# A change to a kernel

A Trainium2 kernel in raw Bass. Each change is traced through the code before it is run; then its result is given, and at the end why.

## The inputs

From the reference program:

~~~python
D_MODEL = 1024
BATCH = 1
SEQ = 512
DEPTH = 2
BLOCK = 128
NORM_EPS = 1e-6
SWA_WINDOW = 128
SWA_HEADS = 4
SWA_KV_HEADS = 2
SWA_HEAD_DIM = 64
CONV_WIDTH = 256
CONV_K = 3
MLA_HEADS = 4
MLA_Q_RANK = 256
MLA_KV_RANK = 128
MLA_NOPE_DIM = 64
MLA_ROPE_DIM = 32
MLA_V_DIM = 64
ROPE_THETA = 10000.0
SB_HEADS = 4
SB_HEAD_DIM = 64
GROUP_WIDTH = 256
N_GROUPS = 4
D_MIX = GROUP_WIDTH * N_GROUPS
A_Q = SWA_HEADS * SWA_HEAD_DIM
A_KV = SWA_KV_HEADS * SWA_HEAD_DIM
SB_W = SB_HEADS * SB_HEAD_DIM
IN_SIZES = (A_Q, A_KV, A_KV,
            CONV_WIDTH, CONV_WIDTH, CONV_WIDTH,
            MLA_Q_RANK, MLA_KV_RANK, MLA_ROPE_DIM,
            SB_W, SB_W, SB_W,
            D_MIX)
D_IN = int(sum(IN_SIZES))
SPLIT_IDX = [int(v) for v in np.cumsum(IN_SIZES)[:-1]]
GRID_W = 64
CTX_LEN = 256
HEAD_DIM = 64
ATTN_W = D_MODEL // 2
N_Q_HEADS = ATTN_W // HEAD_DIM
N_KV_HEADS = max(1, N_Q_HEADS // 4)
GQA_GROUP = N_Q_HEADS // N_KV_HEADS
KV_W = N_KV_HEADS * HEAD_DIM
Q0 = 0
def setup_inputs(seed=0):
    out = dict(first_inputs(seed))
    for name, value in second_inputs(seed + 1).items():
        if name != "x":
            out[name + "_2"] = value
    return out
def setup_inputs(seed=0):
    import zlib
    import numpy as np
    out = dict(_drawn_inputs(seed))
    spreads = {}
    factors = {'attn_sinks': 5.289,
     'conv_b': 8.0,
     'mla_q_norm': 5.051,
     'mla_kv_norm': 3.468,
     'ctx_2': 3.787,
     'g_pre_mix_2': 4.657,
     'g_post_mix_2': 4.634,
     'g_pre_ffn_2': 3.259,
     'g_post_ffn_2': 4.749,
     'g_q_2': 8.0,
     'g_k_2': 8.0,
     'b_hy_conv_2': 8.0,
     'hy_b1_2': 8.0,
     'hy_fr1_2': 8.0,
     'hy_b2_2': 7.226,
     'hy_fr2_2': 8.0,
     'b_ffn_conv_2': 8.0}
    for name, (base, spread) in spreads.items():
        noise = np.random.default_rng([zlib.crc32(name.encode()), seed]).standard_normal(out[name].shape)
        drawn = base * np.exp(spread * noise) if base else spread * noise
        out[name] = jnp.asarray(drawn.astype(out[name].dtype))
    for name, factor in factors.items():
        out[name] = (out[name] * factor).astype(out[name].dtype)
    return out
~~~

## The kernel

This version passes the check below. Parts that the changes do not touch are left out, as marked.

~~~python
from contextlib import ExitStack
import concourse.bass as bass
from concourse import mybir
from concourse.alu_op_type import AluOpType as ALU
F32 = mybir.dt.float32
I32 = mybir.dt.int32
F32R = mybir.dt.float32r
ACT = mybir.ActivationFunctionType
AX_X = mybir.AxisListType.X
P = 128
D = 1024
SBUF0 = 1152
# ... lines 13 to 16 left out
T = 512
NT = T // P
A_H, A_D = 4, 64
M_H, M_N, M_R = 4, 64, 32
M_K = M_N + M_R
AQ, AK, AV, CQ, CKV, DQ, DK, DV, BB, BC, BX, GATE = 0, 2, 3, 4, 6, 7, 9, 11, 13, 15, 17, 19
KRC = 27
NH = 28
R1 = 4
W1N = NH + KD
SLOT_TO_H = [AQ, AQ + 1, AK, AV, CQ, CQ + 1, CKV, KRC] + list(range(DQ, KRC))
RM, MODN = 2, 48
MODF, MODH = MODN // DEPTH, 16 // DEPTH
MODR = MODF + MODH
P_PRE, P_POST, P_GRP, P_CW, P_CB, P_GCQ, P_GCKV, P_SINK, NP1 = 0, 8, 16, 24, 30, 32, 34, 35, 39
C_ONES, C_ID, C_END = 0, 128, 804
C_NTRI, C_NONE, C_CAUS, C_PREV, C_SWAP, C_FREQ = 256, 384, 512, 640, 768, 800
C_BD, C_SW2, C_FD, C_END2 = 256, 384, 512, 768
R2 = 4
LC = 256
Q_H, KV_H, H_D = 8, 2, 64
FK = 22
W2N = 14 + KD + 2 * FK + FK
(P_GPM, P_GPOM, P_GPF, P_GPOF, P_GQ, P_GK, P_HCW, P_HCB, P_B1, P_FR1, P_B2, P_FR2, P_HB,
 P_FCW, P_FCB, P_W1, P_W2, P_W3, NP2) = (
    0, 8, 16, 24, 32, 33, 34, 52, 58, 59, 60, 61, 62, 64, 196, 240, 304, 368, 880)
FSTART = 1
INV_2PI = 0.15915494309189535
MAGIC = 12582912.0
TP_A, TP_B, TP_C = 6.28125, 0.0019340515136718750, 1.2556659146e-06
PI = 3.14159274
HALF_PI = 1.5707963267948966
class Link:
    def __init__(self, eng, sem, base):
        self.eng, self.sem, self.base, self.n = eng, sem, base, 0
    def __call__(self, ins):
        ins.then_inc(self.sem, 1)
        self.n += 1
        self.eng.wait_ge(self.sem, self.base + self.n)
LINK_DVE1 = 93
PER1 = dict(
    params=16, w_hi=W1N, w_lo_a=W1N, w_lo_b=W1N, x_squared=KD, x_summed=1, sum_read=8, rstd_ready=8, xs_ready=KD,
    xh_ready=KD, xl_a=4, xl_b=4, yh_ready=KD, yl_a=4, yl_b=4, mod_used=2 * MODN // DEPTH + MODH, mods_ready=2,
    acc_ready=36, acc0_free=18, acc1_free=18, lat_up=8, kr_ready=1, lat_squared=3, lat_summed=2, lat_ready=3,
    qc_in=4, kvc_in=4, swap_ready=5, rot_ready=5, kr_copied=4,
    vt_ready=6, vt_copied=6, sc_ready=32, negmax=32, p_exp=32, p_norm=32, pt_ready=32, pt_copied=32,
    o_ready=16, o_copied=16, z_ready=8, z_ln=8, sp_done=8, sp_summed=4, wz_ready=8, a_exp=8,
    sbo_ready=2, sbo_copied=2, conv_done=2, y_squared=8, y_summed=4, y_normed=8,
    gate_sig=8, gate_mul=8, y_ready=8, z_squared=KD, z_added=KD - 2, z_summed=1, zn_ready=KD // 2, x_updated_a=4, x_updated_b=4,
    link_act=32, link_dve=LINK_DVE1,
)
START = dict(x_updated_a=4, x_updated_b=4, sum_read=1, acc0_free=1, acc1_free=1, rot_ready=1, acc_ready=1, mod_used=1, z_added=1,
             w_lo_a=R1, w_lo_b=R1)
def counts2(blocks, queries_ctx):
    tiles = Q_H * blocks
    return dict(
        w2_hi=W2N, w2_lo_a=W2N, w2_lo_b=W2N, xh2=16, yh2=8, yl2_a=4, yl2_b=4, gt2=FK, gh2=FK,
        loaded2=16, loaded_f=48, tables_f=32, tables_h=32, md_ready=1, x2_squared=16, x2_summed=2, sum2_read=9, rstd2=9,
        xs2=16, xl2=16, acc2=80, acc2_0_free=40, acc2_1_free=40, down_used=20,
        hn_squared=5, hn_summed=5, hn_normed=5, turn_ready=5, hn_turned=5, v2_ready=1, v2_copied=1,
# ... lines 77 to 87 stand in the diff
    acc2="acc_ready", sc2="sc_ready", neg2="negmax", pe2="p_exp", pn2="p_norm", pt2="pt_ready", pc2="pt_copied",
    o2="o_ready", oc2="o_copied", x2_updated_a="x_updated_a", x2_updated_b="x_updated_b")
def base2(name):
    one = SHARED.get(name)
    return START2.get(name, 0) + (DEPTH * PER1[one] + START.get(one, 0) if one else 0)
def freed(j):
    if j < 14:
        return "acc2", j + 1
    if j < 22:
        return "acc2", 20 + (j - 14) + 1
    if j < 22 + 2 * FK:
        return "acc2", 28 + (j - 22) + 1
    d = j - 22 - 2 * FK
    return ("acc2", 72 + 4) if d == 10 else ("down_used", d + 1 if d < 10 else d)
def ends_in(c):
    return [d for d in range(FK - 2) if c * FK <= 8 * d + 7 < (c + 1) * FK]
LATENT_BANKS = (3, 4, 5, 3, 4, 5, 3, 4)
def tiles1():
    swa = [("a", h, i) for i in range(NT) for h in (0, 3, 2, 1)]
    return swa + [("m", h, i) for i in range(NT) for h in range(M_H)]
def mods_before(r):
    return 2 * min(r, 16) + min(max(r - 16, 0), MODH) + 2 * max(r - 16 - MODH, 0)
def slot_of_mod(i):
    return 22 + 2 * i + 1 if i < FK else 22 + 2 * FK + DOWN_MODS[i - FK]
DOWN_MODS = sorted(list(range(20)) + [2, 5, 8, 11, 14, 17])
def build(nc, x_in, ctx_in, pos, w1, mla_w, p1, consts, consts2, cond, wmod, modp, w2, p2, tables, tabs_c, rope2, out):
    with ExitStack() as ctx:
        def sb(name, col, n, dt=F32):
            return nc.alloc_sbuf_tensor_at(name, [P, n], dt, offset=SBUF0 + 4 * col)
        ps_t = ctx.enter_context(nc.psum_tensor("banks", [P, 8 * 512], F32))
        ps = [ps_t[:, i * 512:(i + 1) * 512] for i in range(8)]
        names = list(PER1)
        sm = {n: ctx.enter_context(nc.semaphore(n)) for n in names}
        w_landed = [ctx.enter_context(nc.semaphore(f"w_landed{s}")) for s in range(R1)]
        mod_landed = [ctx.enter_context(nc.semaphore(f"mod_landed{s}")) for s in range(RM)]
        PC, PX = counts2(LC // P, True), counts2(NT, False)
        for name in ("w2_hi", "w2_lo_a", "w2_lo_b"):
            PC[name] = W2N + 2
        sm2 = {n: sm[SHARED[n]] if n in SHARED else ctx.enter_context(nc.semaphore(n)) for n in PX}
        KV1 = ("kv_loaded", "kv_md", "kv_squared", "kv_summed", "kv_rstd", "kv_xs", "kv_xh", "kv_xl", "kv_acc", "kv_taken",
               "kv_ksq", "kv_ksum", "kv_krstd", "kv_tr", "kv_done", "kv_link")
        sk = {n: ctx.enter_context(nc.semaphore(n)) for n in KV1}
        tables_u = [ctx.enter_context(nc.semaphore(f"tables_u{i}")) for i in range(2)]
        conv_left = [ctx.enter_context(nc.semaphore(f"conv_left{i}")) for i in range(2)]
        ctx_loaded = ctx.enter_context(nc.semaphore("ctx_loaded"))
        x_loaded = [ctx.enter_context(nc.semaphore(f"x_loaded{i}")) for i in range(2)]
        par_loaded = ctx.enter_context(nc.semaphore("par_loaded"))
        masks_ready = ctx.enter_context(nc.semaphore("masks_ready"))
        consts_loaded = ctx.enter_context(nc.semaphore("consts_loaded"))
        cond_loaded = ctx.enter_context(nc.semaphore("cond_loaded"))
        waits_passed = ctx.enter_context(nc.semaphore("waits_passed"))
        small_set = ctx.enter_context(nc.semaphore("small_set"))
        rope_ready = ctx.enter_context(nc.semaphore("rope_ready"))
        link_rope = ctx.enter_context(nc.semaphore("link_rope"))
        sin_in = ctx.enter_context(nc.semaphore("sin_in"))
        out_written = ctx.enter_context(nc.semaphore("out_written"))
        x_t = sb("x_t", 0, 4096)
        xh_t, xl_t = sb("xh_t", 4096, 4096, F32R), sb("xl_t", 8192, 4096, F32R)
        xw_t = sb("xw_t", 4096, 8192)
        big = sb("big", 12288, 28 * 512)
# ... lines 148 to 169 left out
        sp_ts = [sb("sp_even", 30720, 2560), big[:, 0:2560]]
        a_t = big[:, 6656:9216]
# ... lines 172 to 178 left out
        H = [big[:, c * 512:(c + 1) * 512] for c in range(28)]
        Y = [y_t[:, c * 512:(c + 1) * 512] for c in range(KD)]
# ... lines 181 to 190 left out
        half_scratch = big[:, 5632:6656]
# ... lines 192 to 221 left out
        def view2(is_ctx):
# ... lines 223 to 226 left out
            return dict(
                L=n, B=b, X=cut(big, KD, 8192) if is_ctx else X, XH=cut(xh_t, KD), XL=cut(xl_t, KD), Y=cut(y_t, KD), PX=cut(big, 8),
                H=cut(big, 28), UC=cut(big, 6, 8 * n), GH=cut(gh_t, FK), GL=cut(gl_t, FK), AG=cut(prob_t, 2), AV=cut(prob_t, 2, 1024),
                SG=cut(v3_t, 2), Z=(cut(y_t, KD), cut(qh_t if is_ctx else xw_t, KD)),
                ZSQ=(cut(big, KD), cut(kh_t, KD) if is_ctx else cut(xw_t, KD, 4096)), HF=[big[:, 14 * n + i * 512:14 * n + (i + 1) * 512] for i in range(b)],
                HP=[big[:, 18 * n + i * 256:18 * n + (i + 1) * 256] for i in range(b)],
                HM=[big[:, 20 * n + i * 256:20 * n + (i + 1) * 256] for i in range(b)],
                DEC=[big[:, 22 * n + i * 512:22 * n + (i + 1) * 512] for i in range(b)],
                ZT=big[0:33, 26 * n:27 * n], HABS=big[:, 26 * n:26 * n + 256], H12=big[0:64, 27 * n:28 * n],
                FG=[big[:, 14 * n + i * 512:14 * n + (i + 1) * 512] for i in range(b)],
                UT=[big[:, 26 * n + i * 256:26 * n + (i + 1) * 256] for i in range(b)],
                PM=[big[:, 14 * n + i * 1024:14 * n + (i + 1) * 1024] for i in range(b // 2)],
                UM=[big[:, 18 * n + i * 1024:18 * n + (i + 1) * 1024] for i in range(b // 2)],
                CROSS=[big[:, 22 * n + i * 1024:22 * n + (i + 1) * 1024] for i in range(b // 2)],
                SPEC=[m_t[:, 2048 + i * 1024:3072 + i * 1024] for i in range(b // 2)],
                TC=[TABC[:, i * h:(i + 1) * h] for i in range(b)], TS=[TABS[:, i * h:(i + 1) * h] for i in range(b)],
# ... lines 243 to 248 left out
                tiles=[(i, j, half) for i in range(b) for j in range(4) for half in range(2)],
# ... lines 250 to 252 left out
        def parity(t, b, blocks):
            odd, k = divmod(b, blocks // 2)
            return t.rearrange("p (t e) -> p e t", e=2)[:, odd, k * P:(k + 1) * P]
# ... lines 256 to 263 left out
            def at2(name, i):
                if not is_ctx and l == 0 and name in ("w2_hi", "w2_lo_a", "w2_lo_b") and 1 <= i <= 4:
                    i -= 2
                if not is_ctx and name == "loaded2":
                    i -= 16
                i += base2(name)
                return sm2[name], i if is_ctx else l * PX[name] + PC[name] + i
# ... lines 271 to 311 left out
        def _(sp):
# ... lines 313 to 355 left out
            sp.dma_start(big[:, 8192:10240].rearrange("p (c t) -> p c t", c=KD), ctx_in.rearrange("c p t -> p c t")).then_inc(ctx_loaded, 16)
            def loads2(is_ctx, l):
# ... lines 358 to 360 left out
                n, b, layer = v["L"], v["B"], 0 if is_ctx else l
# ... lines 362 to 380 left out
                sp.dma_start(big[:, 22 * n:22 * n + 512 * b], tab[6][:, 0:512 * b]).then_inc(sm2["loaded_f"], 16)
# ... lines 382 to 430 left out
        def _(pe):
# ... lines 432 to 438 left out
            with pe.Fori(0, DEPTH) as l:
# ... lines 440 to 541 left out
                def half_product(j, part):
                    acc, hi, lo = ps[j % 2], WH[j % 2], WL[j % 2]
                    if part == 0:
# ... lines 545 to 640 left out
                pieces = [(j, part) for j in range(16, NH) for part in range(2)]
# ... lines 642 to 711 left out
            def run2(is_ctx, l):
# ... lines 713 to 715 left out
                n, B, Y2, PX2, TC, TS = v["L"], v["B"], v["Y"], v["PX"], v["TC"], v["TS"]
                tiles = v["tiles"]
# ... lines 718 to 777 left out
                def filter_out():
# ... lines 779 to 781 left out
                    for b in range(B):
# ... lines 783 to 789 left out
                def spectrum(f):
# ... lines 791 to 794 left out
                    for e in (1, 0):
                        bank, half = ps[6 + e], range(e * B // 2, (e + 1) * B // 2)
# ... lines 797 to 803 left out
                def values2():
                    pe.wait_ge(*at2("flt_decayed", B))
                    pe.wait_ge(*at2("acc2_0_free", 1))
                    pe.sem_inc(waits_passed, 1)
                    for b in range(B):
                        mm = pe.transpose(ps[4][:, b * P:(b + 1) * P], PX2[0][:, b * P:(b + 1) * P], ident)
                    mm.then_inc(sm2["v2_ready"], 1)
                def fourier_in():
# ... lines 812 to 815 left out
                    pe.wait_ge(*at2("spec_copied", B // 2))
                    for b in range(B):
                        bank = ps[4 + b]
                        for i in range(2):
                            mm = pe.matmul(bank[:, i * 256:(i + 1) * 256], parity(PX2[6 + i], b, B), cst[:, C_FD:C_FD + 256],
                                           start=True, stop=True)
                        mm.then_inc(sm2["four_ready"], 1)
                between = {1: [lambda: filter_layer(0)], 3: [lambda: filter_layer(1), lambda: head_sum(0)],
# ... lines 824 to 826 left out
                           9: ([lambda: spectrum(1)] if B > 2 else []) + [filter_norm, lambda: head_turn(1)],
# ... lines 828 to 862 left out
                pe.wait_ge(*at2("four_copied", B))
                sum_begin(6)
                for i in range(2):
                    for e in (1, 0):
                        dst, half = ps[(7, 2)[i]][:, 0:n // 2] if e else acc(14 + i, n // 2), range(e * B // 2, (e + 1) * B // 2)
# ... lines 868 to 874 left out
                pairs = len(tiles) // 2
                HALF = [slice(0, 64), slice(64, 128)]
                def scores(p):
                    b, j, _ = tiles[2 * p]
                    if p == 0:
# ... lines 880 to 882 left out
                        pe.wait_ge(*at2("four_copied", B))
                    else:
                        pe.wait_ge(*at2("pe2", 2 * p))
                    for c0 in range(0, v["W"], 512):
                        c1 = min(c0 + 512, v["W"])
                        for half, r in enumerate(HALF):
                            o = 1536 + 1024 * half
                            mm = pe.matmul(ps_t[:, o + c0:o + c1], PX2[2 + j][r, b * P:(b + 1) * P], v["K"][r, c0:c1], start=True, stop=True)
                            if c1 == v["W"]:
                                mm.then_inc(sm2["sc2"], 1)
                def probs_t(i):
                    half = i % 2
                    pe.wait_ge(*at2("pn2", i + 1))
                    if i >= 2:
                        pe.wait_ge(*at2("pc2", i - 1))
# ... lines 898 to 907 left out
                    mm.then_inc(sm2["pt2"], 1)
                def values_p(p):
                    pe.wait_ge(*at2("pc2", 2 * p + 2))
# ... lines 911 to 915 left out
                            mm = pe.matmul(ps[0][r, 0:P], v["V"][k][:, r], v["PT"][half][:, k * P:(k + 1) * P], start=k == 0, stop=k == KB - 1)
                    mm.then_inc(sm2["o2"], 1)
                def fourier_out():
                    pe.wait_ge(*at2("acc2_0_free", 8))
                    pe.wait_ge(*at2("acc2_1_free", 8))
                    for i in range(2):
                        dst = acc(16 + i)
                        for k in range(2):
                            mm = pe.matmul(dst, par2[:, NP2 + k * 256 + i * P:NP2 + k * 256 + (i + 1) * P], PX2[6 + k], start=k == 0, stop=k == 1)
                        mm.then_inc(sm2["acc2"], 1)
                for p in range(pairs + 2):
                    if p < pairs:
                        scores(p)
                    if p == 0:
                        fourier_out()
                    if 0 <= p - 1 < pairs:
                        probs_t(2 * p - 2)
                        probs_t(2 * p - 1)
                    if 0 <= p - 2 < pairs:
                        values_p(p - 2)
                pe.wait_ge(*at2("u_ready", 2))
                for b in range(B):
                    bank = ps[3 + b % 2]
                    pe.wait_ge(*at2("ut_copied", b - 1)) if b >= 2 else pe.wait_ge(*at2("pe2", len(tiles)))
                    for i in range(2):
                        mm = pe.transpose(bank[:, i * P:(i + 1) * P], parity(v["UC"][2 + i], b, B), ident)
                    mm.then_inc(sm2["ut_ready"], 1)
                pe.wait_ge(*at2("ut_copied", B))
                for f in range(B // 2):
                    for e in (1, 0):
                        bank, half = ((ps[5], ps[6]), (ps[7], ps[2]))[f][e], range(e * B // 2, (e + 1) * B // 2)
                        for b in half:
                            pe.matmul(bank[:, 0:256], TC[b][:, f * P:(f + 1) * P], v["UT"][b], start=b == half[0], stop=b == half[-1])
                        for b in half:
                            mm = pe.matmul(bank[:, 256:512], TS[b][:, f * P:(f + 1) * P], v["UT"][b], start=b == half[0], stop=b == half[-1])
                        if e:
                            mm.then_inc(sm2["us_ready"], 1)
                    mm.then_inc(sm2["us_ready"], 1)
                pe.wait_ge(*at2("oc2", len(tiles) // 2))
                pe.wait_ge(tables_u[0 if is_ctx else 1], 32 if is_ctx else l * 32 + 32)
                accs = ps[0][:, 0:n], ps[1][:, 0:n]
                def high_pair(chunks):
                    for k in chunks:
                        pe.wait_ge(*at2("yh2", k + 1))
                        for q, dst in enumerate(accs):
                            pe.matmul(dst, WH[q][:, k * P:(k + 1) * P], v["XH"][k], start=k == 0, stop=False)
                            pe.matmul(dst, WL[q][:, k * P:(k + 1) * P], v["XH"][k], start=False, stop=False)
                def low_one(q, chunks):
                    for k in chunks:
                        pe.wait_ge(*at2(("yl2_a", "yl2_b")[k % 2], k // 2 + 1))
                        mm = pe.matmul(accs[q], WH[q][:, k * P:(k + 1) * P], v["XL"][k], start=False, stop=k == KD - 1)
                    return mm
                pe.wait_ge(*at2("acc2_0_free", 9))
                pe.wait_ge(*at2("acc2_1_free", 9))
                pe.wait_ge(*at2("w2_hi", 16))
                pe.wait_ge(*at2("w2_lo_a", 16))
                pe.wait_ge(*at2("w2_lo_b", 16))
                high_pair(range(6))
                outs = [(ps[3 + i][:, 0:n // 2], ps[5 + i][:, 0:n // 2]) for i in range(2)]
                for f in range(B // 2):
# ... lines 976 to 983 stand in the diff
                            pe.matmul(dst, v["UM"][f][:, o:o + P], v["IC"][f][:, cols], start=f == 0, stop=False)
                            mm = pe.matmul(dst, v["UM"][f][:, o + 256:o + 256 + P], v["IS"][f][:, cols], start=False, stop=f == B // 2 - 1)
                        if f == B // 2 - 1:
                            mm.then_inc(sm2["acc2"], 1)
                def z_sum(which):
                    sum_begin((6, 8)[which])
                    pe.wait_ge(*at2("z2_added", (KD - 2) * (which + 1)))
                    pe.matmul(ps[2][:, 0:n], ones, v["ZSQ"][which][0], start=True, stop=False)
                    pe.wait_ge(*at2("z2_squared", KD * (which + 1)))
                    pe.matmul(ps[2][:, 0:n], ones, v["ZSQ"][which][KD - 1], start=False, stop=True).then_inc(sm2["z2_summed"], 1)
                    if not (is_ctx and which):
                        fill(4 if is_ctx else 7)
                low_one(0, (1, 3, 5))
                low_one(1, (1, 3, 5))
                high_pair(range(6, KD))
                for q in range(2):
                    low_one(q, range(6, KD)).then_inc(sm2["acc2"], 1)
                for c in range(2, KD):
                    product3(20 + c, 14 + c)
                z_sum(0)
                sum_begin(7)
                for c in range(KD):
                    pe.wait_ge(*at2("x2_squared", 8 + c + 1))
                    mm = pe.matmul(ps[2][:, 0:n], ones, v["H"][c], start=c == 0, stop=c == KD - 1)
                mm.then_inc(sm2["x2_summed"], 1)
                fill(3 if is_ctx else 6)
                product_pair(28, 22, lambda k: at2("xh2", 8 + k + 1), lambda k: at2("xl2", 8 + k + 1))
                banks = (0, 1, 4, 5)
                for q in range(2, 4):
                    product3(28 + q, 22 + q, ps[banks[q]][:, 0:n])
                with pe.Fori(1, FK // 2) as g:
                    for q in range(4):
                        def later(name, i, step):
                            sem, val = at2(name, i)
                            pe.wait_ge(sem, g * step + val)
                        i, hi, lo, xh, xl = 28 + q, WH[q % 2], WL[q % 2], v["XH"], v["XL"]
                        later(f"acc2_{i % 2}_free", i // 2 - 1, 2)
                        later("w2_hi", 22 + q + 1, 4)
                        dst = ps[banks[q]][:, 0:n]
                        for k in range(KD):
                            pe.matmul(dst, hi[:, k * P:(k + 1) * P], xh[k], start=k == 0, stop=False)
                        later("w2_lo_a", 22 + q + 1, 4)
                        later("w2_lo_b", 22 + q + 1, 4)
                        for k in range(KD):
                            pe.matmul(dst, lo[:, k * P:(k + 1) * P], xh[k], start=False, stop=False)
                        for k in range(KD):
                            mm = pe.matmul(dst, hi[:, k * P:(k + 1) * P], xl[k], start=False, stop=k == KD - 1)
                        mm.then_inc(sm2["acc2"], 1)
                for c in range(KD):
                    dst = acc(72 + c)
                    k = 0
                    while k < FK:
                        t = c * FK + k
                        j, m = 22 + 2 * FK + t // 8, min(8 - t % 8, FK - k)
                        hi, lo = WH[j % 2], WL[j % 2]
                        if t % 8 == 0:
                            pe.wait_ge(*at2("w2_hi", j + 1))
                        for u in range(m):
                            o = (t % 8 + u) * P
# ... lines 1043 to 1067 left out
        def _(act):
# ... lines 1069 to 1251 left out
            def run2(is_ctx, l):
# ... lines 1253 to 1255 left out
                n, B, tiles, per = v["L"], v["B"], v["tiles"], PC if is_ctx else PX
# ... lines 1257 to 1353 left out
                def odd_copy(waits, src, dst):
                    act.wait_ge(*at2(*waits))
                    nc.scalar.activation(dst, src, ACT.Copy).then_inc(sm2["odd_copied"], 1)
# ... lines 1357 to 1359 left out
                between = {1: [lambda: filter_sin(0)], 2: [lambda: head_square(0)],
# ... lines 1361 to 1363 left out
                           7: [lambda: odd_copy(("spec_ready", 1), ps[7][:], v["SPEC"][0][:, 512:1024]), lambda: head_rstd(3)], 8: [lambda: head_rstd(4)],
                           9: [lambda: odd_copy(("spec_ready", 3), ps[7][:], v["SPEC"][1][:, 512:1024])] if B > 2 else []}
# ... lines 1366 to 1380 left out
                for i in range(2):
                    odd_copy(("four_ready", B + 1 + i), ps[(7, 2)[i]][:, 0:n // 2], v["PX"][6 + i][:, n // 2:n])
                for p in range(len(tiles) // 2 + 1):
                    if p < len(tiles) // 2:
                        for i in (2 * p, 2 * p + 1):
                            half = i % 2
                            act.wait_ge(*at2("neg2", i + 1))
                            if i >= 2:
                                act.wait_ge(*at2("pt2", i - 1))
                            nc.scalar.activation(v["PR"][half][:, 0:v["W"]], ps_t[:, 1536 + 1024 * half:1536 + 1024 * half + v["W"]], ACT.Exp,
                                                 bias=st_t[:, 32 + i:33 + i], accum_out=st_t[:, 64 + i:65 + i]).then_inc(sm2["pe2"], 1)
                    if p == 0:
                        take(16, v["Y"][4])
                    if p >= 1:
                        for t in (2 * p - 2, 2 * p - 1):
                            half = t % 2
                            act.wait_ge(*at2("pt2", t + 1))
# ... lines 1398 to 1400 left out
                            nc.scalar.activation(v["PT"][half][:, 0:w], ps[(7, 1)[half]][:, 0:w], ACT.Copy).then_inc(sm2["pc2"], 1)
                act.wait_ge(*at2("oc2", len(tiles) // 2))
                act.wait_ge(*at2("acc2_1_free", 9))
                for c in range(KD):
                    if c in (3, 4) and c - 3 < B // 2:
                        odd_copy(("us_ready", 2 * (c - 3) + 1), ps[(6, 2)[c - 3]][:], v["CROSS"][c - 3][:, 0:512])
                    if c >= 6:
                        act.wait_ge(*at2("hy_out", c - 5))
# ... lines 1409 to 1458 left out
        def _(dve):
# ... lines 1460 to 1480 left out
            for l in range(DEPTH):
# ... lines 1482 to 1484 left out
                def w_low(j):
                    dve.wait_ge(*at("w_hi", j + 1))
                    nc.vector.tensor_tensor(WL[j % 2][:, 512:1024], RING[j % R1][:, 512:1024], WH[j % 2][:, 512:1024].bitcast(F32),
                                            ALU.subtract).then_inc(sm["w_lo_b"], 1)
# ... lines 1489 to 1497 left out
                def x_low(sem_hi, sem_lo, src):
                    for c in range(1, KD, 2):
                        dve.wait_ge(*at(sem_hi, c + 1))
                        nc.vector.tensor_tensor(XL[c], src[c], XH[c].bitcast(F32), ALU.subtract).then_inc(sm[sem_lo], 1)
# ... lines 1502 to 1625 left out
                def y_low(c):
                    dve.wait_ge(*at("yh_ready", c + 1))
                    nc.vector.tensor_tensor(XL[c], Y[c], XH[c].bitcast(F32), ALU.subtract).then_inc(sm["yl_b"], 1)
# ... lines 1629 to 1714 left out
            def run2(is_ctx, l):
# ... lines 1716 to 1718 left out
                n, B, tiles, per = v["L"], v["B"], v["tiles"], PC if is_ctx else PX
# ... lines 1720 to 1736 left out
                def x_low(j):
                    dve.wait_ge(*after_ctx("w2_hi", W2N + j + 1))
                    nc.vector.tensor_tensor(WL[j][:, 512:1024], RING2[(W2N + j) % R2][:, 512:1024], WH[j][:, 512:1024].bitcast(F32),
                                            ALU.subtract).then_inc(sm2["w2_lo_b"], 1)
                def x_early(c):
# ... lines 1742 to 1745 left out
                    elif c in (5, 6):
                        for i in range(4 * c - 20, 4 * c - 16):
                            dve.wait_ge(*at_x("xh2", i + 1))
                            nc.vector.scalar_tensor_tensor(XL[i], HX[i], mdx[:, i:i + 1], XH[i].bitcast(F32), ALU.add, ALU.subtract).then_inc(sm2["xl2"], 1)
# ... lines 1750 to 1758 left out
                def kv_xl():
                    for c in range(KD):
                        dve.wait_ge(sk["kv_xh"], c + 1)
                        nc.vector.scalar_tensor_tensor(XNL[c], XN[c], md[:, SH1 + c:SH1 + c + 1], XNH[c].bitcast(F32),
                                                       ALU.add, ALU.subtract).then_inc(sk["kv_xl"], 1)
                def kv_low(j):
                    dve.wait_ge(*after_ctx("w2_hi", KV_AT + j + 1))
                    nc.vector.tensor_tensor(WL[j][:, 512:1024], RING2[(KV_AT + j) % R2][:, 512:1024], WH[j][:, 512:1024].bitcast(F32),
                                            ALU.subtract).then_inc(sm2["w2_lo_b"], 1)
# ... lines 1768 to 1772 left out
                def pre_norm(which, r, g, shift):
# ... lines 1774 to 1776 left out
                    for c in range(KD):
                        dve.wait_ge(*at2("xh2", 8 * which + c + 1))
                        nc.vector.scalar_tensor_tensor(v["XL"][c], v["H"][c], md[:, shift + c:shift + c + 1], v["XH"][c].bitcast(F32),
                                                       ALU.add, ALU.subtract).then_inc(sm2["xl2"], 1)
                def w_low(j):
                    dve.wait_ge(*at2("w2_hi", j + 1))
                    nc.vector.tensor_tensor(WL[j % 2][:, 512:1024], slot2(j)[:, 512:1024], WH[j % 2][:, 512:1024].bitcast(F32),
                                            ALU.subtract).then_inc(sm2["w2_lo_b"], 1)
# ... lines 1785 to 1806 left out
                def filter_decay():
                    for b in range(B):
                        dve.wait_ge(*at2("flt_h", b + 1))
                        nc.vector.tensor_tensor(v["HF"][b], ps[4 + b][:], v["DEC"][b], ALU.mult).then_inc(sm2["flt_decayed"], 1)
                    dve.wait_ge(*at2("flt_decayed", B))
                    for b in range(B):
                        nc.vector.tensor_tensor(v["HP"][b], v["HF"][b][:, 0:256], v["HF"][b][:, 256:512], ALU.add)
                        ins = nc.vector.tensor_tensor(v["HM"][b], v["HF"][b][:, 0:256], v["HF"][b][:, 256:512], ALU.subtract)
                    ins.then_inc(sm2["flt_sums"], 1)
                def filter_abs():
                    nc.vector.tensor_reduce(v["HABS"], big[:, 14 * n:14 * n + 512 * B].rearrange("p (g c) -> p c g", c=256), AX_X, ALU.add,
# ... lines 1818 to 1822 left out
                def spectrum(f):
                    dve.wait_ge(*at2("spec_ready", 2 * f + 2))
                    dve.wait_ge(*at2("odd_copied", f + 1))
                    odd = v["SPEC"][f][:, 512:1024]
                    nc.vector.tensor_tensor(v["SPEC"][f][:, 0:512], ps[6][:], odd, ALU.add)
                    nc.vector.tensor_tensor(odd, ps[6][:], odd, ALU.subtract).then_inc(sm2["spec_copied"], 1)
                def fourier(i):
                    dve.wait_ge(*at2("acc2", 14 + i + 1))
                    dve.wait_ge(*at2("odd_copied", B // 2 + i + 1))
                    even, odd = ps[i][:, 0:n // 2], v["PX"][6 + i][:, n // 2:n]
                    nc.vector.tensor_tensor(v["PX"][6 + i][:, 0:n // 2], even, odd, ALU.add)
                    nc.vector.tensor_tensor(odd, even, odd, ALU.subtract).then_inc(sm2[f"acc2_{i}_free"], 1)
# ... lines 1835 to 1850 left out
                def four_copy():
                    for b in range(B):
# ... lines 1853 to 1860 left out
                between = {1: [lambda: filter_arg(0)], 3: [lambda: filter_arg(1)], 4: [lambda: head_norm(0)],
                           5: [filter_decay, lambda: head_norm(1)], 6: [values2, lambda: head_norm(2)],
                           7: [lambda: spectrum(0), filter_abs, lambda: head_norm(3)], 8: [lambda: head_turn(0), lambda: head_norm(4)],
                           9: ([lambda: spectrum(1)] if B > 2 else []) + [filter_inv, lambda: head_turn(1)], 10: [lambda: head_turn(2)], 11: [four_copy, lambda: head_turn(3)],
                           12: [lambda: head_turn(4)]}
                if first:
                    between.update({1: [kv_xs, kv_xl], 2: [lambda: kv_low(0), all_gains, lambda: filter_arg(0)],
                                    3: [lambda: kv_low(1), lambda: w_low(4), lambda: w_low(5), lambda: filter_arg(1)],
                                    4: [kv_keep, lambda: head_norm(0)]})
                for j in range(14):
                    if j in (1, 3, 5, 7):
                        take(j, v["PX"][j])
                    if j >= 8:
                        conv_sides(j, (P_HCW + j - 8, P_HCW + 12 + j - 8), j - 8, v["UC"][j - 8])
                    if not (first and j in (2, 3)):
                        w_low(j + 2)
                    for step in between.get(j, []):
                        step()
                for i in range(2):
                    nc.vector.tensor_tensor(v["UC"][2 + i], v["UC"][2 + i], v["UC"][4 + i], ALU.mult).then_inc(sm2["u_ready"], 1)
                fourier(0)
                fourier(1)
                pairs = len(tiles) // 2
                def row_max(i):
                    dve.wait_ge(*at2("sc2", i + 1))
                    o = 1536 + 1024 * (i % 2)
                    nc.vector.tensor_reduce(st_t[:, 32 + i:33 + i], ps_t[:, o:o + v["W"]], AX_X, ALU.max, negate=True).then_inc(sm2["neg2"], 1)
                def probs(i):
                    dve.wait_ge(*at2("pe2", i + 1))
                    link(nc.vector.reciprocal(st_t[:, 96 + i:97 + i], st_t[:, 64 + i:65 + i]))
                    pr = v["PR"][i % 2][:, 0:v["W"]]
                    nc.vector.tensor_scalar(pr, pr, st_t[:, 96 + i:97 + i], None, ALU.mult).then_inc(sm2["pn2"], 1)
                def turned_tail(i):
                    half, p = i % 2, i // 2
                    dve.wait_ge(*at2("pt2", 2 * p + 2))
                    if p >= 1:
                        dve.wait_ge(*at2("o2", p))
                    nc.vector.tensor_copy(v["PT"][half][:, 512:v["W"]], ps[2][:, 256 * half:256 * half + v["W"] - 512]).then_inc(sm2["pd2"], 1)
                def outs(p):
                    b, j, _ = tiles[2 * p]
                    dve.wait_ge(*at2("o2", p + 1))
                    nc.vector.tensor_copy(v["Y"][j][:, b * P:(b + 1) * P], ps[0][:, 0:P]).then_inc(sm2["oc2"], 1)
                for p in range(pairs + 2):
                    if p < pairs:
                        row_max(2 * p)
                        row_max(2 * p + 1)
                        probs(2 * p)
                    if 0 <= p - 1 < pairs and v["W"] > 512:
                        turned_tail(2 * p - 2)
                        turned_tail(2 * p - 1)
                    if p < pairs:
                        probs(2 * p + 1)
                    if p == 0:
                        take(17, v["Y"][5])
                    if 0 <= p - 2 < pairs:
                        outs(p - 2)
                def y_low(c):
                    dve.wait_ge(*at2("yh2", c + 1))
                    nc.vector.tensor_tensor(v["XL"][c], v["Y"][c], v["XH"][c].bitcast(F32), ALU.subtract).then_inc(sm2["yl2_b"], 1)
                for b in range(B):
                    dve.wait_ge(*at2("ut_ready", b + 1))
# ... lines 1922 to 1928 stand in the diff
                    pm, um, cross, sp = (two(t, 0, 512) for t in (v["PM"][f], v["UM"][f], v["CROSS"][f], v["SPEC"][f]))
                    nc.vector.tensor_tensor(v["PM"][f][:, 0:512], even[:], odd, ALU.add)
                    link(nc.vector.tensor_tensor(v["PM"][f][:, 512:1024], even[:], odd, ALU.subtract))
                    nc.vector.tensor_tensor(um, pm, sp, ALU.mult)
                    nc.vector.tensor_tensor(cross[:, :, 0:256], pm[:, :, 0:256], sp[:, :, 256:512], ALU.mult)
                    link(nc.vector.tensor_tensor(cross[:, :, 256:512], pm[:, :, 256:512], sp[:, :, 0:256], ALU.mult))
                    w = pm
                    nc.vector.tensor_tensor(w[:, :, 0:256], um[:, :, 0:256], um[:, :, 256:512], ALU.subtract)
                    link(nc.vector.tensor_tensor(w[:, :, 256:512], cross[:, :, 0:256], cross[:, :, 256:512], ALU.add))
                    nc.vector.tensor_tensor(v["UM"][f][:, 0:512], v["PM"][f][:, 0:512], v["PM"][f][:, 512:1024], ALU.add)
                    nc.vector.tensor_tensor(v["UM"][f][:, 512:1024], v["PM"][f][:, 0:512], v["PM"][f][:, 512:1024], ALU.subtract).then_inc(sm2["us_done"], 1)
                for c in (1, 3, 5):
                    y_low(c)
                for i in range(2):
                    y = v["Y"][6 + i]
                    turned = y.rearrange("p (t e) -> p e t", e=2)
                    dve.wait_ge(*at2("acc2", 19 + i))
                    nc.vector.scalar_tensor_tensor(turned[:, 0, :], ps[3 + i][:, 0:n // 2], ninv[:, i:i + 1], turned[:, 0, :], ALU.mult, ALU.add)
                    nc.vector.scalar_tensor_tensor(turned[:, 1, :], ps[5 + i][:, 0:n // 2], ninv[:, i:i + 1], turned[:, 1, :], ALU.mult, ALU.add).then_inc(sm2[f"acc2_{i}_free"], 1)
                    dve.wait_ge(*at2(f"acc2_{i}_free", 10))
                    nc.vector.tensor_tensor(y, y, v["UC"][i], ALU.mult).then_inc(sm2["hy_out"], 1)
                y_low(7)
                def z_take(which, c):
                    i, g = (20, 72)[which] + c, (GA1, GA2)[which] + c
                    dve.wait_ge(*at2("z2_squared", 8 * which + c + 1))
                    nc.vector.tensor_scalar(v["Z"][which][c], ps[i % 2][:, 0:n], md[:, g:g + 1], None, ALU.mult).then_inc(sm2[f"acc2_{i % 2}_free"], 1)
                def z_norm(which, r, i_end):
                    dve.wait_ge(*at2("rstd2", r + 1))
                    for b in range(2):
                        dve.wait_ge(*at2(f"acc2_{b}_free", i_end // 2))
                    z, x = v["Z"][which], v["X"]
                    dst = XN if is_ctx and which else x
                    for i in range(KD // 2):
                        pair, r = bass.broadcast_tensor_aps(two((y_t, qh_t if is_ctx else xw_t)[which], i, n), one_of(v["RSTD"][0], n))
                        nc.vector.tensor_tensor(pair, pair, r, ALU.mult).then_inc(sm2["zn2"], 1)
                        dve.wait_ge(*at2("zn2", 4 * which + i + 1))
                        nc.vector.tensor_tensor(dst[2 * i], x[2 * i], z[2 * i], ALU.add).then_inc(sm2["x2_updated_a"], 1)
                        nc.vector.tensor_tensor(dst[2 * i + 1], x[2 * i + 1], z[2 * i + 1], ALU.add).then_inc(sm2["x2_updated_b"], 1)
                for c in range(KD):
                    z_take(0, c)
                    w_low(14 + c + 2)
                z_norm(0, 6, 28)
                dve.wait_ge(*at2("x2_updated_a", 4))
                dve.wait_ge(*at2("x2_updated_b", 4))
                pre_norm(1, 7, G2, SH2)
                def conv_up(t):
                    p = t // 2
                    dst, c, bank = (v["AG"] if t % 2 == 0 else v["AV"])[p % 2], p + FK * (t % 2), ps[(0, 1, 4, 5)[t % 4]]
                    dve.wait_ge(*at2("conv_mid", 6 + t + 1))
                    nc.vector.scalar_tensor_tensor(dst[:, 1:n], bank[:, 0:n - 1], p2c(P_FCW + c), dst[:, 1:n],
                                                   ALU.mult, ALU.add).then_inc(conv_left[0 if is_ctx else 1], 1)
                    dve.wait_ge(conv_left[0 if is_ctx else 1], t + 1 if is_ctx else l * 2 * FK + t + 1)
                    nc.vector.scalar_tensor_tensor(dst[:, 0:n - 1], bank[:, 1:n], p2c(P_FCW + 4 * FK + c), dst[:, 0:n - 1],
                                                   ALU.mult, ALU.add).then_inc(sm2["conv2"], 1)
                    dve.wait_ge(*at2("conv2", 6 + t + 1))
                    dve.sem_inc(sm2[f"acc2_{t % 2}_free"], 1)
                def gate_products(p):
                    sg = v["SG"][p % 2]
                    dve.wait_ge(*at2("gate_sig2", p + 1))
                    nc.vector.tensor_tensor(sg, sg, v["AG"][p % 2], ALU.mult).then_inc(sm2["gate_mul2"], 1)
                    dve.wait_ge(*at2("gate_mul2", p + 1))
                    nc.vector.tensor_tensor(sg, sg, v["AV"][p % 2], ALU.mult).then_inc(sm2["gt2"], 1)
                def gate_low(p):
                    dve.wait_ge(*at2("gh2", p + 1))
                    nc.vector.tensor_tensor(v["GL"][p], v["SG"][p % 2], v["GH"][p].bitcast(F32), ALU.subtract).then_inc(sm2["g_ready"], 1)
# ... lines 1994 to 2036 left out
        def _(pool):
            for name in START2:
                pool.sem_inc(sm2[name], START2[name])
            with pool.Fori(0, DEPTH) as l:
                def at(name, i):
                    return sm[name], l * PER1[name] + i + START.get(name, 0)
                def w_low(j):
                    pool.wait_ge(*at("w_hi", j + 1))
                    pool.tensor_tensor(WL[j % 2][:, 0:512], RING[j % R1][:, 0:512], WH[j % 2][:, 0:512].bitcast(F32),
                                       ALU.subtract).then_inc(sm["w_lo_a"], 1)
                def x_low(sem_hi, sem_lo, src):
                    for c in range(0, KD, 2):
                        pool.wait_ge(*at(sem_hi, c + 1))
                        pool.tensor_tensor(XL[c], src[c], XH[c].bitcast(F32), ALU.subtract).then_inc(sm[sem_lo], 1)
# ... lines 2051 to 2064 left out
            def run2(is_ctx, l):
                at2, landed2, slot2 = at2_of(is_ctx, l)
                v = view2(is_ctx)
                n, B = v["L"], v["B"]
                def w_low(j):
                    pool.wait_ge(*at2("w2_hi", j + 1))
                    pool.tensor_tensor(WL[j % 2][:, 0:512], slot2(j)[:, 0:512], WH[j % 2][:, 0:512].bitcast(F32),
                                       ALU.subtract).then_inc(sm2["w2_lo_a"], 1)
                def y_low(c):
                    pool.wait_ge(*at2("yh2", c + 1))
                    pool.tensor_tensor(v["XL"][c], v["Y"][c], v["XH"][c].bitcast(F32), ALU.subtract).then_inc(sm2["yl2_a"], 1)
                if not is_ctx and l:
                    pool.wait_ge(*at2("x2_updated_b", 0))
                for j in range(16):
                    if j == 4 and not is_ctx and l == 0:
                        for q in range(2):
                            pool.wait_ge(*after_ctx("w2_hi", KV_AT + q + 1))
                            pool.tensor_tensor(WL[q][:, 0:512], RING2[(KV_AT + q) % R2][:, 0:512], WH[q][:, 0:512].bitcast(F32),
                                               ALU.subtract).then_inc(sm2["w2_lo_a"], 1)
# ... lines 2084 to 2096 left out
                with pool.Fori(0, FK // 2) as g:
                    for q in range(4):
                        sem, val = at2("w2_hi", 24 + q + 1)
                        pool.wait_ge(sem, g * 4 + val)
                        pool.tensor_tensor(WL[q % 2][:, 0:512], slot2(24 + q)[:, 0:512], WH[q % 2][:, 0:512].bitcast(F32),
                                           ALU.subtract).then_inc(sm2["w2_lo_a"], 1)
# ... lines 2103 to 2231 left out
~~~

## The check

Each version is built for the chip and then run in the instruction-level simulator with its race detector on. The run must end, and the outputs must be finite and agree with the reference within bounds. A version can fail by a data race, a semaphore race, a deadlock, NaN or inf, wrong values, a read of memory that it has not written, or a refusal by the build. The simulator fills memory that was never written with NaN and refuses most reads of bytes that still belong to an earlier tile.

## Change 1, to the kernel above

~~~diff
--- before.py
+++ after.py
@@ -77,11 +77,11 @@
         flt_in=2, flt_arg=2, flt_sin=2, flt_h=blocks, flt_decayed=blocks, flt_sums=1, flt_abs=1, flt_norm=1,
         flt_inv=1, spec_ready=blocks, spec_copied=blocks // 2, four_ready=blocks + 2, four_copied=blocks,
         conv_mid=50, conv2=50, u_ready=2, ut_ready=blocks, ut_copied=blocks, us_ready=blocks, odd_copied=blocks + 2,
-        us_done=blocks // 2, hy_out=2, sc2=tiles, neg2=tiles, pe2=tiles, pn2=tiles, pt2=tiles, pc2=tiles,
+        us_done=2, hy_out=2, sc2=tiles, neg2=tiles, pe2=tiles, pn2=tiles, pt2=tiles, pc2=tiles,
         pd2=0 if queries_ctx else tiles, o2=tiles // 2, oc2=tiles // 2, z2_squared=16, z2_added=12, z2_summed=2, zn2=8, x2_updated_a=8, x2_updated_b=8,
         gate_sig2=FK, gate_mul2=FK, g_ready=FK, link2_dve=LINK_DVE2[queries_ctx],
     )
-LINK_DVE2 = {True: 51, False: 70}
+LINK_DVE2 = {True: 2 + 51, False: 70}
 START2 = dict(g_ready=2, z2_added=1)
 SHARED = dict(
     w2_hi="w_hi", w2_lo_a="w_lo_a", w2_lo_b="w_lo_b", xh2="xh_ready", yh2="yh_ready", yl2_a="yl_a", yl2_b="yl_b",
@@ -976,8 +976,11 @@
                     if f == B // 2 - 1:
                         low_one(0, (0, 2, 4))
                         low_one(1, (0, 2, 4))
-                    pe.wait_ge(*at2("us_done", f + 1))
+                    if not is_ctx:
+                        pe.wait_ge(*at2("us_done", f + 1))
                     for i in range(2):
+                        if is_ctx:
+                            pe.wait_ge(*at2("us_done", i + 1))
                         for e, dst in enumerate(outs[i]):
                             cols = slice(e * n // 2, (e + 1) * n // 2)
                             o = 512 * e + i * P
@@ -1922,7 +1925,30 @@
                     nc.vector.tensor_copy(v["UT"][b], ps[3 + b % 2][:, 0:256]).then_inc(sm2["ut_copied"], 1)
                 for i in range(2):
                     link(nc.vector.tensor_scalar(v["Y"][6 + i], v["UC"][2 + i], p2c(P_HB + i), None, ALU.mult))
-                for f in range(B // 2):
+                def mirrored_half(i):
+                    def part(t):
+                        return t.rearrange("p (e g c) -> p e g c", e=2, g=2)[:, :, :, i * P:(i + 1) * P]
+                    def side(t):
+                        return t.rearrange("p (g c) -> p g c", g=2)[:, :, i * P:(i + 1) * P]
+                    pm_t, um_t, cross_t = v["PM"][0], v["UM"][0], v["CROSS"][0]
+                    pm, um, sp = part(pm_t), part(um_t), part(v["SPEC"][0])
+                    cross = part(cross_t)
+                    nc.vector.tensor_tensor(um, pm, sp, ALU.mult)
+                    nc.vector.tensor_tensor(cross[:, :, 0, :], pm[:, :, 0, :], sp[:, :, 1, :], ALU.mult)
+                    link(nc.vector.tensor_tensor(cross[:, :, 1, :], pm[:, :, 1, :], sp[:, :, 0, :], ALU.mult))
+                    nc.vector.tensor_tensor(pm[:, :, 0, :], um[:, :, 0, :], um[:, :, 1, :], ALU.subtract)
+                    link(nc.vector.tensor_tensor(pm[:, :, 1, :], cross[:, :, 0, :], cross[:, :, 1, :], ALU.add))
+                    nc.vector.tensor_tensor(side(um_t[:, 0:512]), side(pm_t[:, 0:512]), side(pm_t[:, 512:1024]), ALU.add)
+                    nc.vector.tensor_tensor(side(um_t[:, 512:1024]), side(pm_t[:, 0:512]), side(pm_t[:, 512:1024]), ALU.subtract).then_inc(sm2["us_done"], 1)
+                if is_ctx:
+                    dve.wait_ge(*at2("us_ready", 2))
+                    dve.wait_ge(*at2("odd_copied", B // 2 + 2 + 1))
+                    even, odd = ps[5][:], v["CROSS"][0][:, 0:512]
+                    nc.vector.tensor_tensor(v["PM"][0][:, 0:512], even, odd, ALU.add)
+                    link(nc.vector.tensor_tensor(v["PM"][0][:, 512:1024], even, odd, ALU.subtract))
+                    mirrored_half(0)
+                    mirrored_half(1)
+                for f in range(0 if is_ctx else B // 2):
                     dve.wait_ge(*at2("us_ready", 2 * f + 2))
                     dve.wait_ge(*at2("odd_copied", B // 2 + 2 + f + 1))
                     even, odd = (ps[5], ps[7])[f], v["CROSS"][f][:, 0:512]
~~~

### Trace

1. The hunks, in order.
 - `counts2`: `us_done` goes from `blocks // 2` to 2. For the context pass (`blocks` = 2) that is 1 to 2; for the main pass (`blocks` = 4) it stays 2. `LINK_DVE2[True]` goes from 51 to 53.
 - PE: in the context pass the `us_done` wait moves inside the `i` loop, with value `i + 1`. It touches `UM[0]` and banks 3 to 6.
 - DVE: the context pass gets its own code, with `mirrored_half(0)` and `mirrored_half(1)` over `PM[0]`, `UM[0]`, `CROSS[0]` and `SPEC[0]`. The old `f` loop runs zero times there and stays at two trips for the main pass.

2. The `us_done` totals. The context pass increments once at the end of each half: 1, then 2. `PC["us_done"]` is 2. `at2` for the main pass returns `l * PX[name] + PC[name] + i`. Layer 0 therefore waits for 3 and 4, and its two `f` trips raise the count from 2 to 3 and 4. Layer 1 waits for 5 and 6, with `PX["us_done"]` = 2 increments per layer. The name is in neither `START2` nor the printed `SHARED` entries. All increments come from DVE, in its own order, so no different mix of increments can meet a wait. The counts agree.

3. The link count. The removed context trip had three `link` calls: the `PM` difference, the second `cross` product and the `w` sum. The new code has one for the `PM` difference and two per half, which is 1 + 2·2 = 5. The difference is +2, and 51 + 2 = 53. The two `link` calls on `Y[6 + i]` are unchanged. The main pass keeps 70. This total is right. The line that builds the base for `run2` is left out; its source constant is consistent.

4. Does each half produce the columns PE reads? PE uses `o = 512 * e + i * P` and reads `UM[0][:, o:o + P]` and `o + 256:o + 256 + P`.
 - i=0, e=0: 0..127 and 256..383. i=0, e=1: 512..639 and 768..895.
 - i=1: the same ranges shifted by 128.
 - `side(um_t[:, 0:512])` for i=0 covers 0..127 and 256..383; `side(um_t[:, 512:1024])` covers 512..639 and 768..895. For i=1 both shift by 128.
 The sets match exactly. PE's wait for 1 precedes only the i=0 reads, and its wait for 2 precedes the i=1 reads.

5. Can DVE overwrite what PE reads in the first half? `mirrored_half(1)` starts with `tensor_tensor(um, pm, sp, ALU.mult)`. Its `um` is `part(um_t)` with columns 128..255 of each 256 block: 128..255, 384..511, 640..767, 896..1023. Its last two writes use the same set. PE's i=0 reads occupy the complementary 128 of each block. The ranges interleave but share no byte. The closing line is `[:, :, :, i * P:(i + 1) * P]`.

6. Arithmetic. Each 1024-wide buffer is (e, g, c), with g=0 real and g=1 imaginary. The old code computed `um = pm*sp`, `cross` re = pm re · sp im, and `cross` im = pm im · sp re; then w re = um re − um im and w im = cross sum. The new lines carry the same terms with `[:, :, 0, :]` and `[:, :, 1, :]`. The final sum and difference combine e=0 and e=1 at equal g and c. No term mixes values of c across 128, so splitting c at 128 is valid.

7. Dependencies inside one half on DVE. The Trainium skill's vector engine page warns that the pipeline drain does not make a same-engine read after write safe and that a semaphore is needed.
 - The reads of `pm` by the products follow `link(...)` on the `PM` difference. The earlier `PM` sum is on the same strict FIFO queue, so the `link` on the difference covers it too.
 - `um` and the first `cross` write are read after the `link` on the second `cross` product. The same link covers the overwrite of `pm` after its readers.
 - The first `pm` write (g=0) and the linked one (g=1) precede the `side` reads.
 - The overwrite of `um` by `side` follows the last `um` reader, the subtraction, through that link.
 - The second `side` write carries `us_done`; the first precedes it in the engine's FIFO.
 Is there a dependency from half 0 to half 1? Half 1 reads `pm` and `sp` columns that half 0 never writes, and half 0's unwaited `um` writes are in other columns. None exists.

8. `odd` aliases `CROSS[0][:, 0:512]`. Half 0 writes `CROSS` columns after the linked difference has read `odd`. The `PM` sum read it one op earlier. The alias is safe. ACT writes `odd` under `odd_copied`; the wait is `B // 2 + 2 + 1` = 4, equal to `blocks + 2` = 4, the last one of the pass.

9. PSUM. DVE reads `ps[5][:]` after `us_ready` 2, when both banks 5 and 6 are filled. PE's outs[0] = banks 3 and 5, outs[1] = banks 4 and 6. Could PE write bank 5 while DVE reads it? PE waits for `us_done` 1, reached after half 0, well past the linked difference. Bank 6 is read by ACT's `odd_copy`, which DVE waited for before any `us_done`. Banks 3 and 4 were read by the `UT` copies, covered by `ut_copied` B. Half 1 touches no PSUM, so it cannot collide with PE's writes to banks 3 and 5.

10. Later consumers. DVE reads banks 3 and 5 after `acc2` 19 while PE may write banks 4 and 6: distinct banks. This read now still follows half 1 on DVE. PE's i=1 wait needs only half 1, which DVE issues without waiting on PE. PE's `low_one(…, (0, 2, 4))` comes before both waits and depends on Pool. No cycle forms.

11. Operand legality. `part` gives three free dimensions of 2, 2 and 128. The Trainium skill's SBUF page gives the ISA tensor layout as 4-D, with partitions taken from dim 0, and its DVE scalar operands page calls the layout `s3s3d3_tt` three 3-D patterns. Three free dimensions fit, and here e (step 512) and g (step 256) could even fold into one of 4. All operands inside `mirrored_half` are SBUF F32 on all 128 partitions starting at partition 0, so no quadrant mismatch arises. Slicing one index from g leaves two free dimensions on each operand, with equal shapes.

12. Names and bounds. `PM`, `UM`, `CROSS` and `SPEC` have one entry for B=2, and only index 0 is used. `part` splits 1024 as 2·2·256, `side` splits 512 as 2·256. `SPEC[0]` was fully written by `spectrum(0)`: columns 0..511 and 512..1023. `half_scratch` coincides with the context `CROSS` range 5632..6655; its uses are in left-out lines, while the bytes of `CROSS` used do not change. Any left-out wait on `us_done` 1 in the context pass would now be weaker; no printed line but PE's own changed wait has one.

13. Weighing. No fault appears in counts, columns, dependencies or banks. The riskiest new access is half 1's write to `UM[0]` while PE reads half 0's columns. It is closed by the disjoint slice `i * P:(i + 1) * P`, matched by PE's `o = 512 * e + i * P`. The forecast is that the version passes; the remaining risk is in left-out waits and in how interleaved ranges are compared.

Verdict before the run: it passes the check (chance of passing: 90 in 100).

### Result

The version passed the check. It also gave the right result on a Trainium2 chip.

## Why change 1 passed

A near version failed with a data race:

~~~text
PsumBankConflict: PSUM bank conflict (core 0): PE WRITE(banks) and the earlier DVE READ(banks) both use PSUM bank 5, partitions 0-31, and nothing orders them: the earlier instruction is DVE instruction #1080 and engine PE is only synchronized with DVE instructions through #1078.
Prior Instruction I-16057 : DVE TensorTensor out=[dt.float32@big_53_set+4224:[[14336, 128], [256, 2], [1, 128]]] in=[dt.float32@banks_set+2688:[[4096, 128], [256, 2], [1, 128]], dt.float32@big_53_set+5760:[[14336, 128], [256, 2], [1, 128]]] op=AluOpType.subtract  update:S[link2_dve]++1
[cut]
~~~

From that version to this one:

~~~diff
--- before.py
+++ after.py
@@ -82,5 +82,5 @@
         gate_sig2=FK, gate_mul2=FK, g_ready=FK, link2_dve=LINK_DVE2[queries_ctx],
     )
-LINK_DVE2 = {True: 3 + 51, False: 70}
+LINK_DVE2 = {True: 2 + 51, False: 70}
 START2 = dict(g_ready=2, z2_added=1)
 SHARED = dict(
@@ -1926,5 +1926,4 @@
                 for i in range(2):
                     link(nc.vector.tensor_scalar(v["Y"][6 + i], v["UC"][2 + i], p2c(P_HB + i), None, ALU.mult))
-                UX = big[:, 6144:7168]
                 def mirrored_half(i):
                     def part(t):
@@ -1933,9 +1932,6 @@
                         return t.rearrange("p (g c) -> p g c", g=2)[:, :, i * P:(i + 1) * P]
                     pm_t, um_t, cross_t = v["PM"][0], v["UM"][0], v["CROSS"][0]
-                    even, odd = side(ps[5][:]), side(cross_t[:, 0:512])
                     pm, um, sp = part(pm_t), part(um_t), part(v["SPEC"][0])
-                    cross = part(UX)
-                    nc.vector.tensor_tensor(side(pm_t[:, 0:512]), even, odd, ALU.add)
-                    link(nc.vector.tensor_tensor(side(pm_t[:, 512:1024]), even, odd, ALU.subtract))
+                    cross = part(cross_t)
                     nc.vector.tensor_tensor(um, pm, sp, ALU.mult)
                     nc.vector.tensor_tensor(cross[:, :, 0, :], pm[:, :, 0, :], sp[:, :, 1, :], ALU.mult)
@@ -1948,4 +1944,7 @@
                     dve.wait_ge(*at2("us_ready", 2))
                     dve.wait_ge(*at2("odd_copied", B // 2 + 2 + 1))
+                    even, odd = ps[5][:], v["CROSS"][0][:, 0:512]
+                    nc.vector.tensor_tensor(v["PM"][0][:, 0:512], even, odd, ALU.add)
+                    link(nc.vector.tensor_tensor(v["PM"][0][:, 512:1024], even, odd, ALU.subtract))
                     mirrored_half(0)
                     mirrored_half(1)
~~~

PE writes bank 5 in its first context trip: `outs[0]` holds `ps[3]` and `ps[5]`, and the last DVE gate before that write is `us_done` 1, raised at the end of `mirrored_half(0)`. Every DVE read of the old contents of `ps[5]` must therefore come before that increment. Here `even, odd = ps[5][:], v["CROSS"][0][:, 0:512]` feeds both the sum and the linked difference ahead of `mirrored_half(0)`, and neither half touches PSUM.

The near version took `side(ps[5][:])` inside each half, so half 1 read the bank after `us_done` 1. The message shows this: `banks_set+2688` is 5·512 + 128, `big_53_set+5760` is 5632 + 128, and the output 4224 is 3584 + 512 + 128. That is the half 1 subtract, #1080. PE was synchronized only through #1078, which is likely half 0's increment. The halves use different columns, but the message's rule counts the bank and partitions; the Trainium skill's PSUM page likewise says disjoint columns of one bank and quadrant collide.

In SBUF the split by column is enough: PE's `o = 512 * e + i * P` matches the half's slice. Links fell from six to five, hence `2 + 51`.

The trace in hindsight. The forecast was right. Step 9 decided it: it asked whether PE could write bank 5 during a DVE read, and closed that with `us_done` 1 following the linked difference and with half 1 touching no PSUM. Recounted, 1 + 2·2 = 5 links and 53, the main waits 3 to 6, `odd_copied` 4, and the column sets all hold. Step 13 ranked the `UM[0]` overlap as riskiest, while the near run failed at bank 5. The pass settles for the simulator its doubt about interleaved ranges. Step 3's base line, step 12's uses of `half_scratch` and any unseen `us_done` wait rested on left-out lines.

To carry over. When a completion signal is split so that a consumer starts after the first part, check that every read of the old contents of a PSUM bank the consumer will overwrite behind the first signal alone precedes that signal. Disjoint columns suffice for the SBUF operands here, but not between two engines inside one PSUM bank and quadrant.
